# A change to a kernel

A Trainium2 kernel in Tile. Each change is traced through the code before it is run; then its result is given, and at the end why.

## The inputs

From the reference program:

~~~python
D_MODEL = 1024
BATCH = 1
SEQ = 1024
DEPTH = 1
GRID_W = 64
CTX_LEN = 256
MIX_WIDTH = D_MODEL
POOL_WIDTH = MIX_WIDTH // 2
N_POOL_GROUPS = 4
POOL_GROUP_DIM = POOL_WIDTH // N_POOL_GROUPS
POOL_WINDOWS = (2, 4, 8, 16)
ATTN_WIDTH = MIX_WIDTH - POOL_WIDTH
N_HEADS = 8
HEAD_DIM = ATTN_WIDTH // N_HEADS
NA_KH = 8
NA_KW = 16
NA_QB = 16
NA_KB = 32
NA_NCB = GRID_W // NA_QB
D_FF = 4 * D_MODEL
N_MOD = 6
EPS = 1e-6
kernel_name = 'hybrid_pool_natten_dit_block'
_drawn_inputs = setup_inputs
def setup_inputs(seed: int = 0) -> dict:
    key = jax.random.key(seed)
    ks = jax.random.split(key, 17)
    D = D_MODEL
    nrm = jax.random.normal
    return {
        'x': nrm(ks[0], (BATCH, SEQ, D), jnp.float32),
        'c': nrm(ks[1], (BATCH, D), jnp.float32),
        'ctx': nrm(ks[2], (BATCH, CTX_LEN, D), jnp.float32),
        'c_ctx': nrm(ks[3], (D,), jnp.float32),
        'w_mod': nrm(ks[4], (DEPTH, D, N_MOD * D), jnp.float32) * (0.5 * D ** -0.5),
        'b_mod': nrm(ks[5], (DEPTH, N_MOD * D), jnp.float32) * 0.02,
        'g_pre_mix': 1.0 + 0.1 * nrm(ks[6], (DEPTH, D), jnp.float32),
        'g_post_mix': 1.0 + 0.1 * nrm(ks[7], (DEPTH, D), jnp.float32),
        'g_pre_mlp': 1.0 + 0.1 * nrm(ks[8], (DEPTH, D), jnp.float32),
        'g_post_mlp': 1.0 + 0.1 * nrm(ks[9], (DEPTH, D), jnp.float32),
        'w_in': nrm(ks[10], (DEPTH, D, POOL_WIDTH + 3 * ATTN_WIDTH), jnp.float32) * D ** -0.5,
        'pool_w': nrm(ks[11], (DEPTH, N_POOL_GROUPS, POOL_GROUP_DIM, POOL_GROUP_DIM), jnp.float32) * POOL_GROUP_DIM ** -0.5,
        'pool_scale': 1.0 + 0.1 * nrm(ks[12], (DEPTH, POOL_WIDTH), jnp.float32),
        'rpb': 0.1 * nrm(ks[13], (DEPTH, N_HEADS, 2 * NA_KH - 1, 2 * NA_KW - 1), jnp.float32),
        'w_out': nrm(ks[14], (DEPTH, MIX_WIDTH, D), jnp.float32) * MIX_WIDTH ** -0.5,
        'w_mlp_in': nrm(ks[15], (DEPTH, D, D_FF), jnp.float32) * D ** -0.5,
        'w_mlp_out': nrm(ks[16], (DEPTH, D_FF, D), jnp.float32) * D_FF ** -0.5,
    }
def setup_inputs(seed=0):
    import zlib
    import numpy as np
    out = dict(_drawn_inputs(seed))
    spreads = {}
    factors = {'rpb': 8.0}
    for name, (base, spread) in spreads.items():
        noise = np.random.default_rng([zlib.crc32(name.encode()), seed]).standard_normal(out[name].shape)
        drawn = base * np.exp(spread * noise) if base else spread * noise
        out[name] = __import__('jax').numpy.asarray(drawn.astype(out[name].dtype))
    for name, factor in factors.items():
        out[name] = (out[name] * factor).astype(out[name].dtype)
    return out
~~~

## The kernel

This version passes the check below. Parts that the changes do not touch are left out, as marked.

~~~python
from contextlib import ExitStack, contextmanager
import numpy as np
import concourse.bass as bass
import concourse.tile as tile
from concourse import mybir
from concourse.masks import make_identity
from concourse._compat import with_exitstack
F32 = mybir.dt.float32
F32R = mybir.dt.float32r
AF = mybir.ActivationFunctionType
ALU = mybir.AluOpType
PSUM = bass.MemoryType.PSUM
DRAM = bass.MemoryType.DRAM
P = 128
D = 1024
KT = D // P
SEQ = 1024
NT = SEQ // P
CTX = 256
GW = 64
NH = 8
HD = 64
KH, KW = 8, 16
ROWS = SEQ // GW
DFF = 4096
EPS = 1e-6
WINDOWS = (2, 4, 8, 16)
BIG = 3.0e38
QR, QC = 16, 8
NM = GW // QC
NLOC = 3 * P
NKEY = NLOC + CTX
TR, TC = 31, 31
ULEN = QR * TC - 7
def _mask_table():
    m = np.zeros((P, 2, 3, QR, QC), np.float32)
    kr, kc = np.arange(QR)[:, None], np.arange(QC)[None, :]
    for q in range(P):
        r, c = QR - 1 - q // QC, QC - 1 - q % QC
        rs = min(max(r - KH // 2, 0), ROWS - KH)
        for i in range(3):
            rel = QC * (i - 1) + kc - c
            row = (kr >= rs) & (kr < rs + KH) & (kc >= 0)
            m[q, 0, i] = np.where(row, 0.0, BIG)
            m[q, 1, i] = np.where(row & (rel >= -(KW // 2)) & (rel < KW // 2), 0.0, BIG)
    return m.reshape(P, 2 * NLOC)
def _edge_table():
    e = np.zeros((len(WINDOWS), 16), np.float32)
    for g, w in enumerate(WINDOWS):
        lo, hi = w // 2, w - 1 - w // 2
        for i in range(lo):
            e[g, i] = 1.0 / (i + hi + 1)
        for i in range(hi):
            t = SEQ - hi + i
            e[g, 8 + i] = 1.0 / (SEQ - (t - lo))
    return e.reshape(1, -1)
def _pick_table():
    e = np.zeros((P, 4), np.float32)
    for w in range(2):
        for v in range(2):
            e[32 * w + v, 2 * w + v] = e[64 + 32 * w + v, 2 * w + v] = 1.0
    return e
@with_exitstack
def hybrid_block(ctx, tc, x, ctx_in, w_mod, b_mod, gp1, gp2, w_in, pool_w, rpb, w_out, w1, w2, vectors,
                 mask, edge, out):
    nc = tc.nc
    sub, mul, add = ALU.subtract, ALU.mult, ALU.add
    const = ctx.enter_context(tc.tile_pool(name="const", bufs=1))
    wraw = ctx.enter_context(tc.tile_pool(name="wraw", bufs=4))
    whl = ctx.enter_context(tc.tile_pool(name="whl", bufs=8))
    act = ctx.enter_context(tc.tile_pool(name="act", bufs=33))
    small = ctx.enter_context(tc.tile_pool(name="small", bufs=1))
    dram = ctx.enter_context(tc.tile_pool(name="dram", bufs=1, space=DRAM))
    def cst(name, shape, dt=F32):
        return const.tile(shape, dt, tag=name, name=name)
    def sm(name, n, bufs=1):
        return small.tile([P, n], F32, tag=name.split("_")[0], name=name, bufs=bufs)
    def page(name, dt=F32):
        return act.tile([P, 1024], dt, tag="pg", name=name)
    @contextmanager
    def in_order(*engines):
        block = nc.cur_bb
        n = len(block.bb.instructions)
        last = {}
        yield last
        assert nc.cur_bb is block
        for i in block.bb.instructions[n:]:
            if i.engine in engines:
                if i.engine in last:
                    tc.add_manual_dep(i, last[i.engine].name,
                                      mybir.DependencyInfo(mybir.DependencyClass.NoSync, mybir.DependencyReason.DATA),
                                      reason="order")
                last[i.engine] = i
    tiles = lambda a: a.rearrange("(r m c) d -> m r c d", r=QR, m=NM)
    xg, og = tiles(x), tiles(out)
# ... lines 96 to 100 left out
    nc.vector.memset(nhalf, -0.5)
    def mean_square(junk, src, ms):
        nc.scalar.activation(junk, src, AF.Square, scale=D ** -0.5, accum_out=ms)
    def rsqrt_of(name, ms, more=None):
        v = sm(f"v{name}", 1, 4)
        if more is None:
            nc.vector.tensor_scalar_add(v, ms, EPS)
        else:
            nc.vector.scalar_tensor_tensor(v, ms, EPS, more, add, add)
        r = sm(f"r{name}", 1, 4)
        nc.gpsimd.tensor_tensor(r, v, nhalf, ALU.pow)
        return r
    def split(src, hi, lo):
        nc.scalar.copy(hi, src)
        nc.vector.tensor_tensor(lo, src, hi.bitcast(F32), sub)
    def load(name, src):
        raw = wraw.tile([P, 1024], F32, tag="raw", name=f"{name}w")
        nc.sync.dma_start(raw.rearrange("p (a b) -> p a b", b=src.shape[-1]), src)
        return raw
    def high_low(name, raw):
        hi = whl.tile([P, 1024], F32R, tag="hl", name=f"{name}h")
        lo = whl.tile([P, 1024], F32R, tag="hl", name=f"{name}l")
        split(raw, hi, lo)
        return hi, lo
    def weights(name, src):
        return high_low(name, load(name, src))
    def pair(w, kk, c0, n):
        return w[2 * kk * P : (2 * kk + 2) * P, c0 : c0 + n].rearrange("(a p) f -> p a f", p=P)
    def wk(w, k, lo, c, n):
        return w[k // 2][lo][:, (k % 2) * 512 + c : (k % 2) * 512 + c + n]
    def three(ps, ahi, alo, bhi, blo, first, last, more=False):
        nc.tensor.matmul(ps, ahi, bhi, start=first, stop=False, skip_group_check=more)
        nc.tensor.matmul(ps, ahi, blo, start=False, stop=False, skip_group_check=more)
        nc.tensor.matmul(ps, alo, bhi, start=False, stop=last, skip_group_check=more)
    def modulated(tmp, name, src, scale, shift, hi, lo, n, on_act=False):
        h = tmp.tile([P, 512], F32, tag="t", name=f"{name}t")
        if on_act:
            nc.scalar.activation(h[:, :n], src, AF.Identity, bias=shift, scale=scale)
            nc.scalar.copy(hi, h[:, :n])
        else:
            nc.scalar.activation(hi, src, AF.Identity, bias=shift, scale=scale)
            nc.vector.tensor_scalar(h[:, :n], src, scale, shift, mul, add)
        nc.vector.tensor_tensor(lo, h[:, :n], hi.bitcast(F32), sub)
    def mod_sum(name, c, alloc, sT):
        acc = alloc(f"acc{name}")
        nc.gpsimd.memset(acc, 0.0)
        nc.gpsimd.dma_start(acc[0:1, :], b_mod[c * D : (c + 1) * D].rearrange("(o d) -> o d", o=1))
        yield acc
        for k in range(KT):
            w = load(f"wm{name}_{k}", w_mod[k * P : (k + 1) * P, c * D : (c + 1) * D])
            nc.vector.scalar_tensor_tensor(acc, w, sT[:, k : k + 1], acc, mul, add)
            yield acc
    def mod_gate(name, acc, gp, bank):
        g = load(f"gp{name}", gp.rearrange("(o d) -> o d", o=1).to_broadcast([P, D]).rearrange("p (a b) -> p a b", a=2))
        for h in range(2):
            hs = slice(h * 512, (h + 1) * 512)
            ps = bank(f"pg{name}{h}")
            nc.tensor.matmul(ps, ones, acc[:, hs], start=True, stop=True)
            nc.vector.tensor_tensor(acc[:, hs], ps, g[:, hs], mul)
    def mod_column(name, acc, bank):
        ps = bank(f"pc{name}")
        for k in range(KT):
            nc.tensor.matmul(ps[:, k : k + 1], acc[:, k * P : (k + 1) * P], ones[:, 0:1], start=True, stop=True)
        return ps[:, :KT]
    sx = cst("sx", [P, KT])
    a2, s2 = cst("a2", [P, KT]), cst("s2", [P, KT])
    with tc.tile_pool(name="ps1", bufs=8, space=PSUM) as ps1, tc.tile_pool(name="tmp1", bufs=3) as tmp:
        def bank(name):
            return ps1.tile([P, 512], F32, tag="mm", name=name)
        def once(name, shape):
            return tmp.tile(shape, F32, tag=name, name=name, bufs=1)
        ET = mybir.EngineType
        startup = ExitStack()
        last = startup.enter_context(in_order(ET.PE, ET.Activation, ET.DVE, ET.SP))
# ... lines 175 to 177 left out
        g1c, g2c, pscol, pck = cols[:, 32:40], cols[:, 40:48], cols[:, 48:52], cols[:, 52:56]
        def token_tile(name, src):
            t = page(name)
            nc.sync.dma_start(t, src)
            return t
        def mod_load(q, kh, w):
            src = w_mod[:, w * D + q * 256 : w * D + (q + 1) * 256].rearrange("(h k p) f -> h p k f", p=P, h=2)
            t = page(f"wm{q}_{kh}_{w}")
            nc.sync.dma_start(t.rearrange("p (k f) -> p k f", k=4), src[kh])
            return t
# ... lines 188 to 204 left out
        def normalise(name, pages):
            jk = page(f"jk{name}")
            rs = []
            for i, t in enumerate(pages + [None]):
                if t is not None:
                    ms = sm(f"ms{name}_{i}", 1, 4)
                    mean_square(jk, t, ms)
                    rs.append(rsqrt_of(f"t{name}_{i}", ms))
                if i:
                    nc.vector.tensor_scalar_mul(pages[i - 1], pages[i - 1], rs[i - 1])
        def turned(name, pages, k):
            pt = bank(name)
            for i, t in enumerate(pages):
                nc.tensor.transpose(pt[:, i * P : (i + 1) * P], t[:, k * P : (k + 1) * P], ident)
            return pt
# ... lines 220 to 231 left out
        s1 = [cst(f"s1{v}", [P, KT]) for v in range(2)]
        def mod_rows(q):
            pm = bank(f"pm{q}")[:, :256]
            for k in range(KT):
                for w in range(2):
                    c = 2 * (k % 2) + w
                    o = (k % 4) * 256
                    nc.tensor.matmul(pm[32 * c : 32 * c + 32, :], sT[:, k, :], wm[q][k // 4][w][:, o : o + 256],
                                     start=(k < 2), stop=(k >= KT - 2))
            mr = tmp.tile([P, 256], F32, tag="mrow", name=f"mrow{q}", bufs=2)
            nc.scalar.copy(mr, pm)
            return mr
        def shift_scale(q, mr):
            pt = bank(f"pmt{q}")
            for j in range(2):
                nc.tensor.matmul(pt[:, 4 * j : 4 * j + 4], mr[:, j * P : (j + 1) * P], pck, start=True, stop=True)
            pv = pt[:, :8].rearrange("p (j w v) -> p w v j", w=2, v=2)
            hs = slice(2 * q, 2 * q + 2)
            for v in range(2):
                nc.vector.tensor_tensor(a1[v][:, hs], pv[:, 1, v], b_sc[:, hs], add)
                nc.vector.tensor_tensor(a1[v][:, hs], a1[v][:, hs], g1c[:, hs], mul)
                nc.vector.tensor_tensor(s1[v][:, hs], pv[:, 0, v], b_sh[:, hs], add)
        hx = [[None] * KT for _ in range(2)]
        def latent(b, k, src):
            h = page(f"hx{b}_{k}", F32R)
            modulated(tmp, f"hx{b}_{k}", src, a1[0][:, k : k + 1], s1[0][:, k : k + 1], h[:, :512], h[:, 512:], 512,
                      on_act=(b == 1))
            hx[b][k] = h
        def feature_group(ps, w, c, b, ks):
            for k in ks:
                h = hx[b][k]
                three(ps, wk(w, k, 0, c, P), wk(w, k, 1, c, P), h[:, :512], h[:, 512:], k == 0, k == KT - 1)
# ... lines 264 to 266 left out
        def quarter(q):
            wgt.append(high_low(f"wk{q}", raw_k[q]))
            return mod_rows(q)
# ... lines 270 to 302 left out
        def background(n=1):
            for _ in range(n):
                while rest:
                    try:
                        next(rest[0])
                        break
                    except StopIteration:
                        rest.pop(0)
        def mod_features(name, c, use):
            for acc in mod_sum(name, c, page, sx):
                yield
            use(mod_column(name, acc, bank))
        rest.append(mod_features("sh", 3, lambda p: nc.vector.tensor_copy(s2, p)))
        rest.append(mod_features("sc", 4, lambda p: nc.vector.scalar_tensor_tensor(a2, p, 1.0, g2c, add, mul)))
        def in_group(name, c0):
            return [weights(f"{name}{kk}", pair(w_in, kk, c0, 512)) for kk in range(KT // 2)]
        def token_group(ps, w, hk):
            for k in range(KT):
                hi, lo = hk(k)
                three(ps, hi, lo, wk(w, k, 0, 0, 512), wk(w, k, 1, 0, 512), k == 0, k == KT - 1)
# ... lines 323 to 344 left out
        for i in range(2):
# ... lines 346 to 350 left out
            for j in range(4):
                nc.tensor.transpose(pt[:, j * P : (j + 1) * P], kct[:, i, j * P : (j + 1) * P], ident)
            nc.scalar.copy(kcp.rearrange("p (j i t) -> p i j t", j=4, i=2)[:, i],
                               pt.rearrange("p (j t) -> p j t", j=4))
        kc = kcp.rearrange("p (j t) -> p j t", j=4)
        vp = [page(f"v{i}") for i in range(4)]
        for m in range(NM):
            ps = bank(f"pv{m}")
            token_group(ps, wgt, lat_tok(m // 4, m % 4))
            nc.scalar.copy(vp[m // 2][:, (m % 2) * 512 : (m % 2) * 512 + 512], ps)
            background()
        vb = [vp[m // 2][:, (m % 2) * 512 : (m % 2) * 512 + 512] for m in range(NM)]
        wgt = in_group("wu", 0)
        pwt = once("pwt", [P, 4, P])
        nc.sync.dma_start(pwt, pool_w.rearrange("g c d -> c g d"))
        edg = once("edg", [P, 4, 16])
        nc.sync.dma_start(edg, edge.rearrange("o (g e) -> o g e", g=4).to_broadcast([P, 4, 16]))
        yT, dT = [], []
        def pooled(g):
            up, w = yT[g], WINDOWS[g]
            lo, hi = w // 2, w - 1 - w // 2
            bufs = [page(f"sa{g}"), page(f"sb{g}")]
            cur, span, i = up, 1, 0
            while span < w:
                nxt = bufs[i % 2]
                i += 1
                n = SEQ - 2 * span + 1
                nc.vector.tensor_tensor(nxt[:, :n], cur[:, :n], cur[:, span : span + n], add)
                cur, span = nxt, 2 * span
            ed = tmp.tile([P, 16], F32, tag="ed", name=f"ed{g}", bufs=2)
            nc.vector.reduce_sum(ed[:, 0:1], up[:, 0 : hi + 1], axis=mybir.AxisListType.X)
            for q in range(1, lo):
                nc.vector.tensor_tensor(ed[:, q : q + 1], ed[:, q - 1 : q], up[:, hi + q : hi + q + 1], add)
            if hi:
                nc.vector.reduce_sum(ed[:, 7 + hi : 8 + hi], up[:, SEQ - 1 - lo : SEQ], axis=mybir.AxisListType.X)
            for q in range(hi - 2, -1, -1):
                t = SEQ - hi + q
                nc.vector.tensor_tensor(ed[:, 8 + q : 9 + q], ed[:, 9 + q : 10 + q], up[:, t - lo : t - lo + 1], add)
            dp = bufs[i % 2]
            nc.vector.scalar_tensor_tensor(dp[:, lo : SEQ - hi], cur[:, : SEQ - w + 1], 1.0 / w,
                                           up[:, lo : SEQ - hi], mul, sub)
            nc.vector.tensor_tensor(ed[:, :lo], ed[:, :lo], edg[:, g, :lo], mul)
            nc.vector.tensor_tensor(dp[:, :lo], ed[:, :lo], up[:, :lo], sub)
            if hi:
                nc.vector.tensor_tensor(ed[:, 8 : 8 + hi], ed[:, 8 : 8 + hi], edg[:, g, 8 : 8 + hi], mul)
                nc.vector.tensor_tensor(dp[:, SEQ - hi :], ed[:, 8 : 8 + hi], up[:, SEQ - hi :], sub)
            return dp
        def pool_out(g, dp):
            dv = dp.rearrange("p (r m c) -> p m r c", r=QR, m=NM)
            for b in range(2):
                ps = bank(f"py{g}_{b}")
                nc.tensor.matmul(ps, pwt[:, g, :], dv[:, 4 * b : 4 * b + 4], start=True, stop=True)
                nc.scalar.activation(yT[g][:, b * 512 : (b + 1) * 512], ps, AF.Identity, scale=pscol[:, g : g + 1])
        for g in range(4):
            up = page(f"u{g}")
            for b in range(2):
                ps = bank(f"pu{g}_{b}")
                feature_group(ps, wgt, g * P, b, range(KT))
                nc.scalar.copy(up.rearrange("p (r m c) -> p m r c", r=QR, m=NM)[:, 4 * b : 4 * b + 4],
                                   ps.rearrange("p (m r c) -> p m r c", m=4, r=QR))
                background()
            yT.append(up)
            dT.append(pooled(g))
            if g:
                pool_out(g - 1, dT[g - 1])
        background(99)
        wgt = in_group("wq", 512)
        qT = [[None] * 2 for _ in range(4)]
        for b in range(2):
            for j in range(4):
                ps = bank(f"pq{j}_{b}")
                feature_group(ps, wgt, j * P, b, range(KT))
                if b == 0 and j == 0:
                    pool_out(3, dT[3])
                if j % 2 == 0:
                    qp = page(f"q{b}_{j}")
                qT[j][b] = qp[:, (j % 2) * 512 : (j % 2) * 512 + 512]
                nc.scalar.activation(qT[j][b].rearrange("p (m t) -> p m t", t=P)[:, :, ::-1],
                                     ps.rearrange("p (m t) -> p m t", t=P), AF.Identity, scale=-(HD ** -0.5))
    mix = [[None] * 8 for _ in range(2)]
    with (
        tc.tile_pool(name="ps_s", bufs=2, space=PSUM) as ps_s,
        tc.tile_pool(name="ps_t", bufs=2, space=PSUM) as ps_t,
        tc.tile_pool(name="ps_o", bufs=2, space=PSUM) as ps_o,
        tc.tile_pool(name="att", bufs=1) as att,
    ):
        mskp = page("msk")[:, : 2 * NLOC]
        nc.sync.dma_start(mskp, mask)
        msk = mskp.rearrange("p (a i r c) -> p a i r c", a=2, i=3, r=QR)
        tabs = [[page(f"tab{i}{e}") for e in range(2)] for i in range(2)]
# ... lines 441 to 443 left out
        def tables(j):
            u = page(f"U{j}").rearrange("p (e t) -> p e t", e=2)
            for e in range(2):
                base = rpb.offset + (2 * j + e) * TR * TC
                nc.sync.dma_start(u[:, e, :ULEN], bass.AP(tensor=rpb.tensor, offset=base,
                                                                 ap=[[TC, QR], [1, QC], [1, ULEN]]))
            for e in range(2):
                uv = u[:, e, : QR * TC].rearrange("p (r c) -> p r c", c=TC)
                t = tabs[j % 2][e]
                for a, o in ((1, 0), (0, NKEY)):
                    for i in range(3):
                        nc.gpsimd.tensor_tensor(
                            t[:, o + i * P : o + (i + 1) * P].rearrange("p (r c) -> p r c", c=QC),
                            msk[:, a, i], uv[:, :, i * QC : (i + 1) * QC], sub)
        units = [(j, m) for j in range(4) for m in range(NM)]
        probs, least, sums, turns, outs = {}, {}, {}, {}, {}
        def scores(i):
            j, m = units[i]
            inner = 0 < m < NM - 1
            n = NKEY if inner else 4 * P
            o = 1 if m == 0 else 0
            q = qT[j][m // 4]
            cols = slice((m % 4) * P, (m % 4 + 1) * P)
            heads = [slice(e * HD, (e + 1) * HD) for e in range(2)]
            S = [ps_s.tile([P, 1024], F32, tag="S", name=f"S{j}_{m}_{e}") for e in range(2)]
            if inner:
                parts = ((128, kT[j][:, (m - 1) * P : (m + 2) * P]), (512, kc[:, j, :]))
            else:
                parts = ((0, kc[:, j, :]), (256, kT[j][:, (m + o - 1) * P : (m + o + 1) * P]))
            for c0, keys in parts:
                for e, hs in enumerate(heads):
                    nc.tensor.matmul(S[e][:, c0 : c0 + keys.shape[1]], q[hs, cols], keys[hs], start=True, stop=True)
            halves = lambda a: a.rearrange("p (a b) -> p a b", a=2)
            for e in range(2):
                t = tabs[j % 2][e]
                sp = att.tile([P, NKEY], F32, tag="sp", name=f"sp{j}_{m}_{e}", bufs=6)[:, :n]
                if inner:
                    s, bt, to = S[e][:, 128:768], t[:, :NKEY], sp
                else:
                    s, to = halves(S[e][:, 0:512]), halves(sp)
                    if o:
                        bt = halves(t[:, 2 * P : 8 * P])[:, :, P:]
                    else:
                        bt = halves(t[:, NLOC : NLOC + 512])
                nm = sm(f"nm_{i}_{e}", 1, 6)
                nc.vector.tensor_tensor_reduce(out=to, in0=s, in1=bt, scale=1.0, scalar=BIG, op0=add, op1=ALU.min,
                                               accum_out=nm)
                probs[i, e] = sp
                least[i, e] = nm
        def exps(i, e):
            su = sm(f"su_{i}_{e}", 1, 6)
            sp = probs[i, e]
            nc.scalar.activation(sp, sp, AF.Exp, bias=least[i, e], scale=-1.0, accum_out=su)
            sums[i, e] = su
        def shares(i):
            for e in range(2):
                ri = sm(f"ri_{i}_{e}", 1, 6)
                nc.vector.reciprocal(ri, sums[i, e])
                nc.vector.tensor_scalar_mul(probs[i, e], probs[i, e], ri)
        def turn(i, e):
            j, m = units[i]
            if e < 2:
                if e == 0:
                    turns[i] = [page(f"pt{i}").rearrange("p (e i t) -> p e i t", e=2, i=4), None]
                t = ps_t.tile([P, 512], F32, tag="T", name=f"T{i}_{e}")
                for c in range(4):
                    nc.tensor.transpose(t[:, c * P : (c + 1) * P], probs[i, e][:, c * P : (c + 1) * P], ident)
                nc.scalar.copy(turns[i][0][:, e], t.rearrange("p (i t) -> p i t", i=4))
            elif 0 < m < NM - 1:
                t = ps_t.tile([P, 512], F32, tag="T", name=f"T{i}_x")
                for e in range(2):
                    nc.tensor.transpose(t[:, e * P : (e + 1) * P], probs[i, e][:, 4 * P : 5 * P], ident)
                px = page(f"px{i}")[:, : 2 * P].rearrange("p (e t) -> p e t", e=2)
                nc.vector.tensor_copy(px, t[:, : 2 * P].rearrange("p (e t) -> p e t", e=2))
                turns[i][1] = px
        def values(i):
            j, m = units[i]
            b = m // 4
            if m % 4 == 0:
                outs[j, b] = ps_o.tile([P, 512], F32, tag="po", name=f"po{j}_{b}")
            po = outs[j, b]
            vc = [vcp[:, 0:512], vcp[:, 512:1024]]
            if 0 < m < NM - 1:
                vs = vb[m - 1 : m + 2] + vc
            else:
                o = 1 if m == 0 else 0
                vs = vc + vb[m + o - 1 : m + o + 1]
            pt, px = turns[i]
            for c, v in enumerate(vs):
                for e in range(2):
                    f = (2 * j + e) * HD
                    nc.tensor.matmul(po[e * HD : (e + 1) * HD, (m % 4) * P : (m % 4 + 1) * P], v[:, f : f + HD],
                                     pt[:, e, c] if c < 4 else px[:, e], start=(c == 0), stop=(c == len(vs) - 1))
            if m % 4 == 3:
                mp = page(f"mix{b}_{4 + j}", F32R)
                hi, lo = (mp[:, o : o + 512].rearrange("p (m t) -> p m t", t=P) for o in (0, 512))
                pv = po.rearrange("p (m t) -> p m t", t=P)[:, :, ::-1]
                nc.scalar.copy(hi, pv)
                nc.vector.tensor_tensor(lo, pv, hi.bitcast(F32), sub)
                mix[b][4 + j] = mp
        N = len(units)
        tables(0)
        gate1 = mod_sum("ga", 2, page, sx)
        with in_order(ET.PE, ET.Activation, ET.DVE):
            for i in range(N + 3):
                if i < N and units[i][1] == 2 and units[i][0] < 3:
                    tables(units[i][0] + 1)
                if i % 3 == 0:
                    G1 = next(gate1, None) or G1
                if i < N:
                    scores(i)
                for e in range(2):
                    if 1 < i <= N + 1:
                        turn(i - 2, e)
                    if i < N:
                        exps(i, e)
                if 0 < i <= N:
                    shares(i - 1)
                if i > 2:
                    values(i - 3)
                if 1 < i <= N + 1:
                    turn(i - 2, 2)
    with tc.tile_pool(name="ps2", bufs=8, space=PSUM) as ps2, tc.tile_pool(name="tmp2", bufs=4) as tmp:
        def bank(name):
            return ps2.tile([P, 512], F32, tag="mm", name=name)
        for g in range(4):
            for b in range(2):
                mp = page(f"mix{b}_{g}", F32R)
                split(yT[g][:, b * 512 : (b + 1) * 512], mp[:, :512], mp[:, 512:])
                mix[b][g] = mp
        mod_gate("a", G1, gp1, bank)
        order = (4, 5, 6, 0, 1, 2, 3, 7)
        ssm = [sm(f"ssm{h}", NT) for h in range(2)]
        mp1 = [page(f"mp1_{t}") for t in range(NT)]
        def out_group(h):
            wo = {kk: weights(f"wo{h}_{kk}", pair(w_out, kk, h * 512, 512)) for kk in (2, 3, 0, 1)}
            hs = slice(h * 512, (h + 1) * 512)
            for t in range(NT):
                b, i = t // 4, t % 4
                ps = bank(f"pw{h}_{t}")
                for n, k in enumerate(order):
                    mp = mix[b][k]
                    three(ps, mp[:, i * P : (i + 1) * P], mp[:, 512 + i * P : 512 + (i + 1) * P],
                          wk(wo, k, 0, 0, 512), wk(wo, k, 1, 0, 512), n == 0, n == 7)
                jk = tmp.tile([P, 512], F32, tag="t", name=f"jo{h}_{t}")
                mean_square(jk, ps, ssm[h][:, t : t + 1])
                nc.vector.tensor_tensor(mp1[t][:, hs], ps, G1[:, hs], mul)
                yield t
        for _ in out_group(0):
            pass
        x1d = [dram.tile([P, D], F32, tag=f"x1_{t}", name=f"x1_{t}") for t in range(NT)]
        tok = {}
        plain = {}
        def normal_pair(b, kp):
            f = page(f"nf{b}_{kp}")
            for o in range(2):
                k = 2 * kp + o
                pt = bank(f"px{b}_{k}")
                for i in range(4):
                    nc.tensor.transpose(pt[:, i * P : (i + 1) * P], mp1[4 * b + i][:, k * P : (k + 1) * P], ident)
                fo = f[:, o * 512 : (o + 1) * 512]
                if b and o:
                    nc.vector.tensor_scalar(fo, pt, a2[:, k : k + 1], s2[:, k : k + 1], mul, add)
                else:
                    nc.scalar.activation(fo, pt, AF.Identity, bias=s2[:, k : k + 1], scale=a2[:, k : k + 1])
            return f
        def token_part(name, kp, f):
            hi, lo = page(f"th{name}_{kp}", F32R), page(f"tl{name}_{kp}", F32R)
            split(f, hi, lo)
            tok[name, kp] = hi, lo
        def first_half():
            for kp in (0, 1, 2, 3):
                plain[0, kp] = normal_pair(0, kp)
                token_part("B11" if kp < 2 else "B21", kp % 2, plain[0, kp])
        def second_half():
            for kp in range(2):
                b11, b21 = plain[0, kp], plain[0, kp + 2]
                b12, b22 = normal_pair(1, kp), normal_pair(1, kp + 2)
                t1, t2 = page(f"t1_{kp}"), page(f"t2_{kp}")
                nc.vector.tensor_tensor(t1, b12, b11, sub)
                nc.vector.tensor_tensor(t2, b22, t1, sub)
                token_part("T2", kp, t2)
                token_part("T1", kp, t1)
                nc.vector.tensor_tensor(b12, b22, b12, sub)
                token_part("T3", kp, b12)
                token_part("B22", kp, b22)
                nc.vector.tensor_tensor(b21, b21, t2, sub)
                token_part("T4", kp, b21)
        for t in out_group(1):
            rs = rsqrt_of(f"m_{t}", ssm[0][:, t : t + 1], ssm[1][:, t : t + 1])
            xt = page(f"xr{t}")
            nc.sync.dma_start(xt, xg[t])
            nc.vector.scalar_tensor_tensor(xt, mp1[t], rs, xt, mul, add)
            nc.gpsimd.dma_start(x1d[t], xt)
            ms = sm(f"sx_{t}", 1, 2)
            mean_square(mp1[t], xt, ms)
            nc.vector.tensor_scalar_mul(mp1[t], xt, rsqrt_of(f"n_{t}", ms))
            if t == 4:
                first_half()
        NF = DFF // P
        NPAIR = NF // 2
        EARLY = 5
        hidd = [[dram.tile([P, 512], F32, tag=f"hd{b}_{f}", name=f"hd{b}_{f}") for f in range(NF)] for b in range(2)]
        def weight_parts(p, which):
            raw = []
            for kh in range(2):
                r = load(f"wa{p}_{kh}_{which[0]}", w1[kh * 512 : (kh + 1) * 512, p * 256 : (p + 1) * 256]
                         .rearrange("(a p) f -> p a f", p=P))
                raw.append(r.rearrange("p (a f) -> p a f", a=4))
            a = {(i, kh): raw[kh][:, :, i * P : (i + 1) * P] for i in range(2) for kh in range(2)}
            blocks = lambda v: v.rearrange("p (a f) -> p a f", a=4)
            made = {}
            def combined(n, x, y, op):
                made[n] = blocks(tmp.tile([P, 512], F32, tag="t", name=f"{n}_{p}"))
                nc.vector.tensor_tensor(made[n], x, y, op)
            for n in which:
                if n == "S2":
                    combined("S1", a[1, 0], a[1, 1], add)
                    combined("S2", made["S1"], a[0, 0], sub)
                elif n == "S3":
                    combined("S3", a[0, 0], a[1, 0], sub)
                elif n == "S4":
                    combined("S4", a[0, 1], made["S2"], sub)
                src = {"A11": a[0, 0], "A12": a[0, 1], "A22": a[1, 1]}.get(n)
                if src is None:
                    src = made[n]
                w = whl.tile([P, 1024], F32R, tag="hl", name=f"wp{n}_{p}")
                split(src, blocks(w[:, :512]), blocks(w[:, 512:]))
                yield w
        def product(ps, w, name, begin):
            for k in range(4):
                hi, lo = (t[:, (k % 2) * 512 : (k % 2) * 512 + 512] for t in tok[name, k // 2])
                three(ps, w[:, k * P : (k + 1) * P], w[:, 512 + k * P : 512 + (k + 1) * P], hi, lo,
                      begin and k == 0, k == 3, more=not begin)
        def part(name):
            return tmp.tile([P, 512], F32, tag="z", name=name, bufs=7)
        def squared(p, i, b, src):
            r = part(f"r{p}_{i}_{b}")
            nc.scalar.activation(r, src, AF.Relu)
            nc.scalar.activation(r, r, AF.Square)
            nc.scalar.dma_start(hidd[b][2 * p + i], r)
        early = {}
        def pair_first(p):
            x = bank(f"phx{p}")
            product(x, next(parts), "B11", True)
            s1 = part(f"s1_{p}")
            nc.scalar.copy(s1, x)
            return x, s1
        def pair_second(p, x):
            product(x, next(parts), "B21", False)
            squared(p, 0, 0, x)
        def lookahead(gens, n):
            ahead = []
            for g in gens:
                for w in g:
                    ahead.append(w)
                    if len(ahead) > n:
                        yield ahead.pop(0)
            yield from ahead
        def sequence():
            for p in range(0, EARLY, 2):
                both = [weight_parts(q, ("A11", "A12")) for q in (p, p + 1) if q < EARLY]
                for _ in range(2):
                    for g in both:
                        yield next(g)
            for p in range(NPAIR):
                yield from weight_parts(p, ("S2", "S1", "S3", "S4", "A22") if p < EARLY else
                                        ("A11", "S2", "S1", "S3", "A12", "S4", "A22"))
        parts = lookahead([sequence()], 4)
        gate2 = mod_sum("gb", 5, page, sx)
        with in_order(ET.PE):
            for p in range(0, EARLY, 2):
                both = [q for q in (p, p + 1) if q < EARLY]
                for q in both:
                    early[q] = pair_first(q)
                for q in both:
                    pair_second(q, early[q][0])
                if p == 0:
                    second_half()
            for p in range(NPAIR):
                x, s1 = early.get(p) or pair_first(p)
                y = bank(f"phy{p}")
                product(y, next(parts), "T2", True)
                u2 = part(f"u2_{p}")
                nc.vector.tensor_tensor(u2, y, s1, add)
                z = bank(f"phz{p}")
                product(z, next(parts), "T1", True)
                s5 = part(f"s5_{p}")
                nc.scalar.copy(s5, z)
                v = bank(f"phv{p}")
                product(v, next(parts), "T3", True)
                c22 = part(f"c22_{p}")
                nc.vector.tensor_tensor(c22, v, u2, add)
                nc.vector.tensor_tensor(c22, c22, s5, add)
                squared(p, 1, 1, c22)
                if p >= EARLY:
                    pair_second(p, x)
                product(z, next(parts), "B22", False)
                c12 = part(f"c12_{p}")
                nc.vector.tensor_tensor(c12, z, u2, add)
                squared(p, 0, 1, c12)
                product(v, next(parts), "T4", False)
                c21 = part(f"c21_{p}")
                nc.vector.tensor_tensor(c21, v, u2, add)
                squared(p, 1, 0, c21)
                if p:
                    G2 = next(gate2, None) or G2
                else:
                    G2 = next(gate2)
        mod_gate("b", G2, gp2, bank)
        FC = 4
        NC = NF // FC
        def split_pages(name, raw):
            hi, lo = page(f"{name}h", F32R), page(f"{name}l", F32R)
            split(raw, hi, lo)
            return hi, lo
        for b in range(2):
            ps = [[bank(f"py{b}_{t}_{h}") for h in range(2)] for t in range(4)]
            for c in range(NC):
                hid = []
                for ff in range(2):
                    r = wraw.tile([P, 1024], F32, tag="raw", name=f"hr{b}_{c}_{ff}")
                    for o in range(2):
                        nc.sync.dma_start(r[:, o * 512 : (o + 1) * 512], hidd[b][c * FC + 2 * ff + o])
                    hid.append(split_pages(f"hid{b}_{c}_{ff}", r))
                wv = [[split_pages(f"wb{b}_{c}_{h}_{ff}", load(f"wb{b}_{c}_{h}_{ff}", pair(w2, c * 2 + ff, h * 512, 512)))
                       for ff in range(2)] for h in range(2)]
                for t in range(4):
                    for h in range(2):
                        for f in range(FC):
                            hh, hl = (v[:, (f % 2) * 512 + t * P : (f % 2) * 512 + (t + 1) * P] for v in hid[f // 2])
                            three(ps[t][h], hh, hl, wk(wv[h], f, 0, 0, 512), wk(wv[h], f, 1, 0, 512),
                                  c == 0 and f == 0, c == NC - 1 and f == FC - 1)
                    if c < NC - 1:
                        continue
                    m = 4 * b + t
                    xt = page(f"xo{m}")
                    nc.sync.dma_start(xt, x1d[m])
                    z = page(f"z{m}")
                    sq = []
                    for h in range(2):
                        y = ps[t][h]
                        sq.append(sm(f"sy{h}_{m}", 1, 2))
                        jk = tmp.tile([P, 512], F32, tag="t", name=f"jy{h}_{m}")
                        mean_square(jk, y, sq[h])
                        nc.vector.tensor_tensor(z[:, h * 512 : (h + 1) * 512], y, G2[:, h * 512 : (h + 1) * 512], mul)
                    rs = rsqrt_of(f"y_{m}", sq[0], sq[1])
                    for h in range(2):
                        hs = slice(h * 512, (h + 1) * 512)
                        nc.vector.scalar_tensor_tensor(xt[:, hs], z[:, hs], rs, xt[:, hs], mul, add)
                        nc.sync.dma_start(og[m][:, :, hs], xt[:, hs])
_OUT = ((1, SEQ, D), "float32")
def kernel(x, c, ctx, c_ctx, w_mod, b_mod, g_pre_mix, g_post_mix, g_pre_mlp, g_post_mlp,
           w_in, pool_w, pool_scale, rpb, w_out, w_mlp_in, w_mlp_out):
    import concourse.bacc as bacc
    from concourse.bass_utils import run_bass_kernel_spmd
    arr = lambda a: np.ascontiguousarray(np.asarray(a))
    rp = np.zeros((NH, TR, TC), np.float32)
    rp[:, KH : KH + 2 * KH - 1, :] = np.asarray(rpb)[0]
    cols = [np.asarray(v).reshape(-1, P).T for v in
            (c, c_ctx, np.asarray(b_mod)[0, : 2 * D], g_pre_mix, g_pre_mlp, pool_scale)]
    ins = {
        "x": arr(x)[0], "ctx": arr(ctx)[0], "w_mod": arr(w_mod)[0], "b_mod": arr(b_mod)[0],
        "gp1": arr(g_post_mix)[0], "gp2": arr(g_post_mlp)[0], "w_in": arr(w_in)[0], "pool_w": arr(pool_w)[0],
        "rpb": rp, "w_out": arr(w_out)[0], "w1": arr(w_mlp_in)[0], "w2": arr(w_mlp_out)[0],
        "vectors": arr(np.concatenate(cols + [_pick_table()], axis=1)), "mask": _mask_table(), "edge": _edge_table(),
    }
    nc = bacc.Bacc("TRN2", target_bir_lowering=False, num_devices=1)
    args = [nc.dram_tensor(f"in_{n}", a.shape, mybir.dt.from_np(a.dtype), kind="ExternalInput").ap()
            for n, a in ins.items()]
    args.append(nc.dram_tensor("out_0", (SEQ, D), F32, kind="ExternalOutput").ap())
    with tile.TileContext(nc) as tc:
        hybrid_block(tc, *args)
    r = run_bass_kernel_spmd(nc, [{f"in_{n}": a for n, a in ins.items()}], core_ids=[0])
    return r.results[0]["out_0"].reshape(1, SEQ, D)
~~~

## The check

Each version is built for the chip and then run in the instruction-level simulator with its race detector on. The run must end, and the outputs must be finite and agree with the reference within bounds. A version can fail by a data race, a semaphore race, a deadlock, NaN or inf, wrong values, a read of memory that it has not written, or a refusal by the build. The simulator fills memory that was never written with NaN and refuses most reads of bytes that still belong to an earlier tile. Tile gives a tile its slot at its first write; tiles of one tag take their slots in the order in which the code first writes them, while other ready work may be reordered; a deadlock over slots is found when the kernel is built.

## Change 1, to the kernel above

~~~diff
--- before.py
+++ after.py
@@ -563,9 +563,10 @@
                     values(i - 3)
                 if 1 < i <= N + 1:
                     turn(i - 2, 2)
-    with tc.tile_pool(name="ps2", bufs=8, space=PSUM) as ps2, tc.tile_pool(name="tmp2", bufs=4) as tmp:
-        def bank(name):
-            return ps2.tile([P, 512], F32, tag="mm", name=name)
+    with tc.tile_pool(name="ps2", bufs=8, space=PSUM) as ps2:
+      def bank(name):
+          return ps2.tile([P, 512], F32, tag="mm", name=name)
+      with tc.tile_pool(name="tmp2", bufs=4) as tmp:
         for g in range(4):
             for b in range(2):
                 mp = page(f"mix{b}_{g}", F32R)
@@ -643,7 +644,8 @@
         NF = DFF // P
         NPAIR = NF // 2
         EARLY = 5
-        hidd = [[dram.tile([P, 512], F32, tag=f"hd{b}_{f}", name=f"hd{b}_{f}") for f in range(NF)] for b in range(2)]
+        hidd = {n: [dram.tile([P, 1024], F32, tag=f"hd{n}_{g}", name=f"hd{n}_{g}") for g in range(NPAIR // 2)]
+                for n in ("A11", "A12", "A22", "S1", "S2", "S3", "S4")}
         def weight_parts(p, which):
             raw = []
             for kh in range(2):
@@ -681,7 +683,9 @@
             r = part(f"r{p}_{i}_{b}")
             nc.scalar.activation(r, src, AF.Relu)
             nc.scalar.activation(r, r, AF.Square)
-            nc.scalar.dma_start(hidd[b][2 * p + i], r)
+            return r
+        def keep(name, p, src):
+            nc.scalar.dma_start(hidd[name][p // 2][:, (p % 2) * 512 : (p % 2) * 512 + 512], src)
         early = {}
         def pair_first(p):
             x = bank(f"phx{p}")
@@ -691,7 +695,9 @@
             return x, s1
         def pair_second(p, x):
             product(x, next(parts), "B21", False)
-            squared(p, 0, 0, x)
+            r = squared(p, 0, 0, x)
+            keep("A11", p, r)
+            return r
         def lookahead(gens, n):
             ahead = []
             for g in gens:
@@ -710,7 +716,6 @@
                 yield from weight_parts(p, ("S2", "S1", "S3", "S4", "A22") if p < EARLY else
                                         ("A11", "S2", "S1", "S3", "A12", "S4", "A22"))
         parts = lookahead([sequence()], 4)
-        gate2 = mod_sum("gb", 5, page, sx)
         with in_order(ET.PE):
             for p in range(0, EARLY, 2):
                 both = [q for q in (p, p + 1) if q < EARLY]
@@ -735,63 +740,140 @@
                 c22 = part(f"c22_{p}")
                 nc.vector.tensor_tensor(c22, v, u2, add)
                 nc.vector.tensor_tensor(c22, c22, s5, add)
-                squared(p, 1, 1, c22)
+                r22 = squared(p, 1, 1, c22)
+                keep("A22", p, r22)
                 if p >= EARLY:
-                    pair_second(p, x)
+                    r11 = pair_second(p, x)
+                else:
+                    r11 = part(f"ra_{p}")
+                    nc.sync.dma_start(r11, hidd["A11"][p // 2][:, (p % 2) * 512 : (p % 2) * 512 + 512])
                 product(z, next(parts), "B22", False)
                 c12 = part(f"c12_{p}")
                 nc.vector.tensor_tensor(c12, z, u2, add)
-                squared(p, 0, 1, c12)
+                r21 = squared(p, 0, 1, c12)
+                sa, sb = page(f"sa{p}"), page(f"sb{p}")
+                nc.vector.tensor_tensor(sa[:, :512], r21, r22, add)
+                keep("S1", p, sa[:, :512])
+                nc.vector.tensor_tensor(sa[:, 512:], sa[:, :512], r11, sub)
+                keep("S2", p, sa[:, 512:])
+                nc.vector.tensor_tensor(sb[:, :512], r11, r21, sub)
+                keep("S3", p, sb[:, :512])
                 product(v, next(parts), "T4", False)
                 c21 = part(f"c21_{p}")
                 nc.vector.tensor_tensor(c21, v, u2, add)
-                squared(p, 1, 0, c21)
-                if p:
-                    G2 = next(gate2, None) or G2
-                else:
-                    G2 = next(gate2)
-        mod_gate("b", G2, gp2, bank)
-        FC = 4
-        NC = NF // FC
-        def split_pages(name, raw):
-            hi, lo = page(f"{name}h", F32R), page(f"{name}l", F32R)
-            split(raw, hi, lo)
+                r12 = squared(p, 1, 0, c21)
+                keep("A12", p, r12)
+                nc.vector.tensor_tensor(sb[:, 512:], r12, sa[:, 512:], sub)
+                keep("S4", p, sb[:, 512:])
+      with tc.tile_pool(name="tmp3", bufs=4) as tmp:
+        NG = NPAIR // 2
+        w2v = w2.rearrange("(k i p) n -> i p k n", i=2, p=P)
+        def columns(raw, i, h, g):
+            nc.sync.dma_start(raw.rearrange("p (a f) -> p a f", a=2), w2v[i][:, 2 * g : 2 * g + 2, h * 512 : (h + 1) * 512])
+            return raw
+        def wcols(name, i, h, g):
+            return columns(wraw.tile([P, 1024], F32, tag="raw", name=f"{name}_{g}"), i, h, g)
+        def hidden(name, g):
+            r = tmp.tile([P, 1024], F32, tag="h", name=f"hr{name}_{g}", bufs=4)
+            nc.sync.dma_start(r, hidd[name][g])
+            hi, lo = page(f"hh{name}_{g}", F32R), page(f"hl{name}_{g}", F32R)
+            split(r, hi, lo)
             return hi, lo
-        for b in range(2):
-            ps = [[bank(f"py{b}_{t}_{h}") for h in range(2)] for t in range(4)]
-            for c in range(NC):
-                hid = []
-                for ff in range(2):
-                    r = wraw.tile([P, 1024], F32, tag="raw", name=f"hr{b}_{c}_{ff}")
-                    for o in range(2):
-                        nc.sync.dma_start(r[:, o * 512 : (o + 1) * 512], hidd[b][c * FC + 2 * ff + o])
-                    hid.append(split_pages(f"hid{b}_{c}_{ff}", r))
-                wv = [[split_pages(f"wb{b}_{c}_{h}_{ff}", load(f"wb{b}_{c}_{h}_{ff}", pair(w2, c * 2 + ff, h * 512, 512)))
-                       for ff in range(2)] for h in range(2)]
-                for t in range(4):
-                    for h in range(2):
-                        for f in range(FC):
-                            hh, hl = (v[:, (f % 2) * 512 + t * P : (f % 2) * 512 + (t + 1) * P] for v in hid[f // 2])
-                            three(ps[t][h], hh, hl, wk(wv[h], f, 0, 0, 512), wk(wv[h], f, 1, 0, 512),
-                                  c == 0 and f == 0, c == NC - 1 and f == FC - 1)
-                    if c < NC - 1:
-                        continue
-                    m = 4 * b + t
-                    xt = page(f"xo{m}")
-                    nc.sync.dma_start(xt, x1d[m])
-                    z = page(f"z{m}")
-                    sq = []
-                    for h in range(2):
-                        y = ps[t][h]
-                        sq.append(sm(f"sy{h}_{m}", 1, 2))
-                        jk = tmp.tile([P, 512], F32, tag="t", name=f"jy{h}_{m}")
-                        mean_square(jk, y, sq[h])
-                        nc.vector.tensor_tensor(z[:, h * 512 : (h + 1) * 512], y, G2[:, h * 512 : (h + 1) * 512], mul)
-                    rs = rsqrt_of(f"y_{m}", sq[0], sq[1])
-                    for h in range(2):
-                        hs = slice(h * 512, (h + 1) * 512)
-                        nc.vector.scalar_tensor_tensor(xt[:, hs], z[:, hs], rs, xt[:, hs], mul, add)
-                        nc.sync.dma_start(og[m][:, :, hs], xt[:, hs])
+        def four(name):
+            return [bank(f"{name}_{t}") for t in range(4)]
+        def halves(name):
+            both = [page(f"{name}{i}") for i in range(2)]
+            return [both[t // 2][:, (t % 2) * 512 : (t % 2) * 512 + 512] for t in range(4)]
+        def token_sums(ps, t, groups, first, last, more):
+            n = 2 * len(groups)
+            for j in range(n):
+                a, w = groups[j // 2]
+                o = (j % 2) * 512
+                three(ps[t], a[0][:, o + t * P : o + (t + 1) * P], a[1][:, o + t * P : o + (t + 1) * P],
+                      w[0][:, o : o + 512], w[1][:, o : o + 512], first and j == 0, last and j == n - 1, more=more)
+        def block_product(ps, groups, first, last, more=False):
+            for t in range(4):
+                token_sums(ps, t, groups, first, last, more)
+        t1, t2 = [], []
+        ends = lambda g: (g == 0, g == NG - 1)
+        gate2 = mod_sum("gb", 5, page, sx)
+        with in_order(ET.PE):
+            x = four("pyx")
+            for g in range(NG):
+                t1.append(columns(page(f"b11_{g}"), 0, 0, g))
+                a, w = hidden("A11", g), high_low(f"b11_{g}", t1[g])
+                block_product(x, [(a, w)], *ends(g))
+                G2 = next(gate2)
+            for G2 in gate2:
+                pass
+            s1 = halves("s1")
+            for t in range(4):
+                nc.scalar.copy(s1[t], x[t])
+            y = four("pyy")
+            for g in range(NG):
+                b12, b22 = wcols("b12", 0, 1, g), wcols("b22", 1, 1, g)
+                nc.vector.tensor_tensor(t1[g], b12, t1[g], sub)
+                t2.append(page(f"t2_{g}"))
+                nc.vector.tensor_tensor(t2[g], b22, t1[g], sub)
+                a, w = hidden("S2", g), high_low(f"t2_{g}", t2[g])
+                block_product(y, [(a, w)], *ends(g))
+                a, w = hidden("A12", g), high_low(f"b21_{g}", wcols("b21", 1, 0, g))
+                block_product(x, [(a, w)], False, g == NG - 1, more=True)
+            u2 = halves("u2")
+            for t in range(4):
+                nc.vector.tensor_tensor(u2[t], y[t], s1[t], add)
+            mod_gate("b", G2, gp2, bank)
+            sq = [sm(f"sy{h}", NT) for h in range(2)]
+            def gated(m, h, src, dst):
+                jk = tmp.tile([P, 512], F32, tag="t", name=f"jy{h}_{m}", bufs=3)
+                mean_square(jk, src, sq[h][:, m : m + 1])
+                nc.vector.tensor_tensor(dst, src, G2[:, h * 512 : (h + 1) * 512], mul)
+            c11 = halves("c11")
+            for t in range(4):
+                gated(t, 0, x[t], c11[t])
+            v, z = four("pyv"), four("pyz")
+            for g in range(NG):
+                b12, b22 = wcols("b12", 0, 1, g), wcols("b22", 1, 1, g)
+                nc.vector.tensor_tensor(b12, b22, b12, sub)
+                a, w = hidden("S3", g), high_low(f"t3_{g}", b12)
+                block_product(v, [(a, w)], *ends(g))
+                a, w = hidden("S1", g), high_low(f"t1_{g}", t1[g])
+                block_product(z, [(a, w)], *ends(g))
+            c22, s5 = halves("c22"), halves("s5")
+            for t in range(4):
+                nc.vector.tensor_tensor(c22[t], v[t], u2[t], add)
+                nc.scalar.copy(s5[t], z[t])
+            for t in range(4):
+                nc.vector.tensor_tensor(c22[t], c22[t], s5[t], add)
+                gated(4 + t, 1, c22[t], c22[t])
+            def finish(m, h, src, other):
+                xt = page(f"xo{m}")
+                nc.sync.dma_start(xt, x1d[m])
+                c = tmp.tile([P, 512], F32, tag="t", name=f"c{m}", bufs=3)
+                nc.vector.tensor_tensor(c, src, u2[m % 4], add)
+                gated(m, h, c, c)
+                rs = rsqrt_of(f"y_{m}", sq[0][:, m : m + 1], sq[1][:, m : m + 1])
+                for hh, y in ((1 - h, other), (h, c)):
+                    hs = slice(hh * 512, (hh + 1) * 512)
+                    nc.vector.scalar_tensor_tensor(xt[:, hs], y, rs, xt[:, hs], mul, add)
+                    nc.sync.dma_start(og[m][:, :, hs], xt[:, hs])
+            FINAL = 2
+            gv, gz = [], []
+            for g in range(NG):
+                b22, b21 = wcols("b22", 1, 1, g), wcols("b21", 1, 0, g)
+                nc.vector.tensor_tensor(b21, b21, t2[g], sub)
+                gv.append((hidden("A22", g), high_low(f"t4_{g}", b21)))
+                if g < NG - FINAL:
+                    block_product(v, gv[g:], False, False, more=True)
+                gz.append((hidden("S4", g), high_low(f"b22_{g}", b22)))
+                if g < NG - FINAL:
+                    block_product(z, gz[g:], False, False, more=True)
+            for t in range(4):
+                token_sums(v, t, gv[-FINAL:], False, True, True)
+                finish(4 + t, 0, v[t], c22[t])
+            for t in range(4):
+                token_sums(z, t, gz[-FINAL:], False, True, True)
+                finish(t, 1, z[t], c11[t])
 _OUT = ((1, SEQ, D), "float32")
 def kernel(x, c, ctx, c_ctx, w_mod, b_mod, g_pre_mix, g_post_mix, g_pre_mlp, g_post_mlp,
            w_in, pool_w, pool_scale, rpb, w_out, w_mlp_in, w_mlp_out):
~~~

### Trace

1. The diff, hunk by hunk.
 - Pools: `ps2` becomes an outer block. `tmp2` closes after the first MLP product, and a new `tmp3` block follows it.
 - `hidd` becomes a dict of seven names × 8 DRAM tiles of [128, 1024].
 - `squared` returns its tile `r` instead of storing it. `keep` stores a half tile. `pair_second` keeps "A11" and returns `r`.
 - `gate2` moves into the second product.
 - Loop over `p`: `r22`, `r11` (a new part `ra_{p}` read back from DRAM when p < EARLY), `r21` and `r12` are kept for combinations in the new pages `sa`, `sb`.
 - The second MLP product is rewritten over tags "mm", "raw", "hl", "pg", "h" and "t", with `sy{h}` now NT wide.

2. Pools. `tmp2` held "t" 4 × 2 KiB and "z" 7 × 2 KiB, which is 22 KiB per partition. `tmp3` holds "h" 4 × 4 KiB and "t" 3 × 2 KiB, also 22 KiB. They are not open together, and `ps2` encloses both, so nesting and space are unchanged here.

3. DRAM contents. `NPAIR` is 16, so p // 2 runs 0..7 and p % 2 picks a half: p = 0 gives tile 0, columns 0:512; p = 9 gives tile 4, columns 512:1024; p = 15 gives tile 7, columns 512:1024. All seven names are kept once per p: A11 in `pair_second`, A22, S1, S2, S3, A12 and S4 in the loop. `hidden` reads only complete tiles, and the early read of `hidd["A11"]` follows a `keep` in the code, a dependence that Tile tracks. No byte is read unwritten.

4. The combinations. In the code, r21 comes from `squared(p, 0, 1, c12)` and r12 from `squared(p, 1, 0, c21)`. S1 = r21 + r22, S2 = S1 − r11, S3 = r11 − r21, S4 = r12 − S2. These are the Winograd sums with the hidden blocks transposed (index i the feature half, b the token half), and `keep("A12", p, r12)` stores feature half 1 of token half 0, which is block A12 of tokens × features. The values agree in form.

5. Pages ("pg", 33). In the first product the `tok` entries B11, B21, T2, T1, T3, B22, T4 have two `kp` and two pages each: 28. `sa` and `sb` of one p make 30, of two p 32. It fits, and the page that the old `gate2` used is no longer there.

6. The tag "z" needs the same count, since four results now live longer. The printed line is `return tmp.tile([P, 512], F32, tag="z", name=name, bufs=7)`, and no hunk touches it. In the early phase, `s1 = part(f"s1_{p}")` is written for p = 0..4. Each is read once, by `nc.vector.tensor_tensor(u2, y, s1, add)` in its own trip of the later loop. The early `r` of `pair_second` goes once its DMA is done. On entering the loop, `s1_0`..`s1_4` hold 5 slots.

7. Trip p = 0, in the order of first writes:
 - `u2_0`: 6 held; its write releases `s1_0`, leaving `s1_1`..`s1_4` and `u2_0`, 5.
 - `s5_0`: 6.
 - `c22_0`: 7. The add of `s5` releases `s5_0`: 6.
 - `r1_1` of b = 1, which is `r22`: 7. The Relu releases `c22_0`: 6.
 - `ra_0`, which is `r11`, since 0 < EARLY: 7.
 - `c12_0`: an eighth tile.
 
8. Question: can any of the seven be released before `c12_0` is written?
 - `r22` has the store `keep("A22", p, r22)`, but also the read `nc.vector.tensor_tensor(sa[:, :512], r21, r22, add)`. That needs `r21`, made by `squared(p, 0, 1, c12)`, which needs `c12_0`.
 - `r11` is read by `nc.vector.tensor_tensor(sa[:, 512:], sa[:, :512], r11, sub)` and by the S3 line, both behind `r21`.
 - `u2_0` is read by `c12_0` itself and then by `c21_0`.
 - `s1_1`..`s1_4` are released by `u2_1`..`u2_4`, tiles of the same tag whose first writes come after `c12_0` in the code; tiles of one tag take slots in that order.
 
 So all seven holders wait, directly or through the tag's order, on `c12_0`, and `c12_0` waits for one of them.

9. Check of the count against the passing code. There, `r` of A22 was released by its own `dma_start`, and `r11` was not read back. Its peak was at `c22_0`: four `s1`, `u2`, `s5`, `c22`, which is 7 and exactly `bufs=7`. At `c12_0` it held four `s1`, `u2` and the new tile, with at most one draining `r`. The same method gives 7 for the old code and 8 for the new, so the count agrees with the constant.

10. Could another order help? `ra_0` is a load with no dependence on compute beyond the stored A11, but it stands before `c12_0` in the tag's order and so takes its slot first. Delaying it would not free a slot for `c12_0`, which comes after it. No reordering of other engines removes a holder, since each hold comes from a data read.

11. The remaining places, briefly.
 - PSUM: in the first product each early `x` is freed by its `pair_second` in the early phase, and a trip of the loop writes at most `x`, `y`, `z`, `v`, so 8 banks suffice, as before. In the second, `x` and `y` make 8; `mod_gate` stands after the `u2` adds that free `y`, and `v`, `z` stand after `gated` frees `x`.
 - Accumulation: each resumed product starts with `first` False in a bank that its own earlier products wrote. The Trainium skill's PSUM page says that a matmul without `first_mm` adds where the bit is set, and engine reads do not alter bits.
 - "hl", 8 slots: the last two groups hold 2 × 4 tiles, exactly 8, with nothing allocated after them.
 - Operands: the new adds run on VectorE with SBUF inputs or one PSUM input, and DMAs touch only SBUF and DRAM.
 - `gate2` yields 9 times: 8 by `next`, the last by the `for`, so `G2` is complete before `mod_gate`.

12. Weighing. The other places close. The slot cycle in "z" at `c12_0` of p = 0 does not depend on a schedule: eight live tiles are needed of seven slots. Slots are settled when the kernel is built, so it should be met before anything is simulated. The forecast is a deadlock over slots.

Verdict before the run: it deadlocks (chance of passing: 3 in 100).

### Result

The version deadlocked.

~~~text
DeadlockException: Deadlock detected!
Tile c12_0_4708 (needed by I-4709, InstTensorTensor from kernel.py::752) is waiting for a slot of tag 'z' of pool 'tmp2' (bufs=7); all of that tag's slots are held by r0_1_1_4685, ra_0_4689, s1_1_4351, s1_2_4515, s1_3_4533, s1_4_4599, u2_0_4638.
Tile wpS1_3_4915 (needed by I-4916, InstTensorCopy from kernel.py::114) is waiting for a slot of tag 'hl' of pool 'whl' (bufs=8); all of that tag's slots are held by wpA22_1_4747, wpA22_2_4871, wpS1_2_4791, wpS2_2_4773, wpS2_3_4897, wpS3_2_4817, wpS4_1_4723, wpS4_2_4847.
Tile wa5_1_A11w_5139 (needed by I-5140, InstDMACopy from kernel.py::118) is waiting for a slot of tag 'raw' of pool 'wraw' (bufs=4); all of that tag's slots are held by wa3_1_S2w_4891, wa4_0_S2w_5013, wa4_1_S2w_5015, wa5_0_A11w_5137.
Tile S2_4_5019 (needed by I-5020, InstTensorTensor from kernel.py::660) is waiting for a slot of tag 't' of pool 'tmp2' (bufs=4); all of that tag's slots are held by S1_3_4893, S1_4_5017, S3_3_4939, S4_3_4969.
If the tiles on a line above must be live at the same time, raise bufs= for their tag or give some of them another tag.
  line 897, in kernel: with tile.TileContext(nc) as tc:
~~~

## Trying a fix

Steps 7 and 8 found it: c12_0 lacks a slot of 'z' (bufs=7), held by s1_1..s1_4, u2_0, r0_1_1 and ra_0. Without ra_0, r21 would still be eighth beside c12_0. The reload belongs in sb; squares of SBUF sums belong in place.

~~~diff
--- before.py
+++ after.py
@@ -681,5 +681,5 @@
             return tmp.tile([P, 512], F32, tag="z", name=name, bufs=7)
         def squared(p, i, b, src):
-            r = part(f"r{p}_{i}_{b}")
+            r = src if i or b else part(f"r{p}_{i}_{b}")
             nc.scalar.activation(r, src, AF.Relu)
             nc.scalar.activation(r, r, AF.Square)
@@ -743,8 +743,9 @@
                 r22 = squared(p, 1, 1, c22)
                 keep("A22", p, r22)
+                sb = page(f"sb{p}")
                 if p >= EARLY:
                     r11 = pair_second(p, x)
                 else:
-                    r11 = part(f"ra_{p}")
+                    r11 = sb[:, :512]
                     nc.sync.dma_start(r11, hidd["A11"][p // 2][:, (p % 2) * 512 : (p % 2) * 512 + 512])
                 product(z, next(parts), "B22", False)
@@ -752,5 +753,5 @@
                 nc.vector.tensor_tensor(c12, z, u2, add)
                 r21 = squared(p, 0, 1, c12)
-                sa, sb = page(f"sa{p}"), page(f"sb{p}")
+                sa = page(f"sa{p}")
                 nc.vector.tensor_tensor(sa[:, :512], r21, r22, add)
                 keep("S1", p, sa[:, :512])
~~~

In trip 0, four s1 tiles, u2, the squared c22 and the squared c12 make seven; c21 then waits only for sums that do not need it. S2 reads sb before S3 overwrites it in place. Pages stay at 28 plus two per trip, and SBUF space is unchanged. The remaining risk is a fault in the rewritten second product that the deadlock hid; its slot counts and signs close on recounting. Chance of passing: 80 in 100.

The patched version passed the check.

The run confirms that the "z" deadlock is gone and the values hold; the version was not run on a chip. The patch cures the fault for the check by removing two live tiles and keeps the whole change. It gives up separate tiles for sum and square, and in the trips with p < EARLY it takes `sb` earlier and lets S3 overwrite `r11` after S2 has read it. The waits for 'hl', 'raw' and 't' in the message went too, though the patch changes no tile of those tags. The squaring in place and the moved reload were not tested apart. Raising `bufs=7` to 9 is another place, which was not tried, if SBUF has room for 4 KiB more per partition.

## Why change 1 failed

The rule is that a tag's tiles take slots in the order of their first writes, and that a cycle of waits over slots is found in the build; it comes from the stated check. Before the change, the `r` of A22 was freed by its own store and A11 was not read back, so no square waited for a later sum.

Squaring into a new tile adds its own need: the Relu writes `r` while it still reads its source, so both hold slots at once.

On a chip. The build stops while the instructions are being ordered, so no program exists and nothing reaches a chip.

The trace in hindsight. The forecast of the trace was right, and by the right cause. Steps 7 and 8 decided it, and they hold: the seven holders that they list are those of the message.

The count stopped at the first tile without a slot. With only `ra_0` moved, the next `squared` would have met the same limit, as the try recounts; no run tested that alone. So the 8 that step 9 gives for the new code is the count at `c12_0` and not the peak: with `r21` in its own tile, four `s1`, `u2`, `r22`, `ra_0`, `c12_0` and `r21` make nine.

The result bears out step 10: no reordering found a free slot. The failing build did not reach a run of step 11's places; the patched version ran through them and passed. No step rested on left-out lines.

To carry over. When a change keeps a pooled tile for a later combination instead of letting its store release it, recount the tag's live tiles at each next first write, and ask whether every holder's last use depends, directly or through the tag's order, on the tile that is waiting. Carry the count past the first tile that finds no slot.
